# A change to a kernel

A Trainium2 kernel in Tile. Each change is traced through the code before it is run; then its result is given, and at the end why.

## The inputs

From the reference program:

~~~python
D_MODEL = 1024
BATCH = 1
SEQ = 2048
DEPTH = 1
HEAD_DIM = 64
ATT_GROUPS = ((128, 1), (512, 4), (2048, 16))
HEADS_PER_GROUP = 4
N_ATT_HEADS = HEADS_PER_GROUP * len(ATT_GROUPS)
ATT_WIDTH = N_ATT_HEADS * HEAD_DIM
ATT_MERGED = HEADS_PER_GROUP * HEAD_DIM
BLK = 128
POOL_WINDOWS = (2, 4, 8, 16)
POOL_GROUP_WIDTH = 3 * D_MODEL // 16
POOL_WIDTH = POOL_GROUP_WIDTH * len(POOL_WINDOWS)
D_FF = 4 * D_MODEL
N_IN = 3 * ATT_WIDTH + POOL_WIDTH + 2 * D_MODEL
NORM_EPS = 1e-6
ALIBI_MAX_BIAS = 8.0
kernel_name = "hybrid_dilated_attn_pool_gated_block"
_drawn_inputs = setup_inputs
def setup_inputs(seed: int = 0) -> dict:
    key = jax.random.key(seed)
    ks = jax.random.split(key, 12)
    f32 = jnp.float32
    def nrm(k, shape, fan_in):
        return jax.random.normal(k, shape, f32) * (fan_in ** -0.5)
    def gain(k, shape):
        return 1.0 + 0.02 * jax.random.normal(k, shape, f32)
    return {
        "x": jax.random.normal(ks[0], (BATCH, SEQ, D_MODEL), f32),
        "norm_mix_g": gain(ks[1], (DEPTH, D_MODEL)),
        "w_in": nrm(ks[2], (DEPTH, D_MODEL, N_IN), D_MODEL),
        "w_att_out": nrm(ks[3], (DEPTH, ATT_MERGED, D_MODEL), ATT_MERGED),
        "w_pool_grp": nrm(ks[4], (DEPTH, len(POOL_WINDOWS), POOL_GROUP_WIDTH, POOL_GROUP_WIDTH),
                          POOL_GROUP_WIDTH),
        "pool_scale": 1.0 + 0.1 * jax.random.normal(ks[5], (DEPTH, POOL_WIDTH), f32),
        "w_pool_out": nrm(ks[6], (DEPTH, POOL_WIDTH, D_MODEL), POOL_WIDTH),
        "w_out": nrm(ks[7], (DEPTH, D_MODEL, D_MODEL), D_MODEL),
        "norm_mlp_g": gain(ks[8], (DEPTH, D_MODEL)),
        "w_mlp_in": nrm(ks[9], (DEPTH, D_MODEL, D_FF), D_MODEL),
        "w_mlp_out": nrm(ks[10], (DEPTH, D_FF, D_MODEL), D_FF),
        "norm_final_g": gain(ks[11], (D_MODEL,)),
    }
def setup_inputs(seed=0):
    import zlib
    import numpy as np
    out = dict(_drawn_inputs(seed))
    spreads = {}
    factors = {'norm_mix_g': 4.755, 'norm_mlp_g': 9.392, 'norm_final_g': 8.002}
    for name, (base, spread) in spreads.items():
        noise = np.random.default_rng([zlib.crc32(name.encode()), seed]).standard_normal(out[name].shape)
        drawn = base * np.exp(spread * noise) if base else spread * noise
        out[name] = __import__('jax').numpy.asarray(drawn.astype(out[name].dtype))
    for name, factor in factors.items():
        out[name] = (out[name] * factor).astype(out[name].dtype)
    return out
~~~

## The kernel

This version passes the check below. Parts that the changes do not touch are left out, as marked.

~~~python
import math
from contextlib import ExitStack
import concourse.bass as bass
import concourse.tile as tile
from concourse import mybir
from concourse.masks import make_identity
from concourse._compat import with_exitstack
F32 = mybir.dt.float32
F32R = mybir.dt.float32r
AF = mybir.ActivationFunctionType
ALU = mybir.AluOpType
AX = mybir.AxisListType
PSUM = bass.MemoryType.PSUM
DRAM = bass.MemoryType.DRAM
P = 128
D = 1024
KD = D // P
SEQ = 2048
C = 512
NCH = SEQ // C
DFF = 4096
HD = 64
HPG = 4
NHEADS = 12
POOL_W = 768
EPS = 1e-6
MASKED = -1.0e30
SLOPES = [2.0 ** (-8.0 * (i + 1) / NHEADS) for i in range(NHEADS)]
DIL = (1, 4, 16)
POOL_SEGS = (
# ... lines 31 to 36 left out
)
H0 = 16
@with_exitstack
def trunk_kernel(ctx: ExitStack, tc, xt, w_qk, w_v, w_pz, w_grp, w_gates, w_att, w_pool, w_o, w_1, w_2, cols, out):
    nc = tc.nc
    const = ctx.enter_context(tc.tile_pool(name="const", bufs=1))
    dram = ctx.enter_context(tc.tile_pool(name="dram", bufs=1, space=DRAM))
    w_pzg_d = dram.tile([POOL_W // P, P, KD * P], F32, name="w_pzg_d")
    v_d = [dram.tile([SEQ, HPG * HD], F32, name=f"v_d{g}") for g in (1, 2)]
    o2_d = dram.tile([P, 2, SEQ], F32, name="o2_d")
    wts_d = dram.tile([NCH, 3, HPG, C], F32, name="wts_d")
    a_d = dram.tile([NCH, P, 2, C], F32, name="a_d")
    p_d = dram.tile([NCH, 6, P, C], F32, name="p_d")
    h_d = dram.tile([KD, P, SEQ], F32, name="h_d")
    ident = const.tile([P, P], F32, name="ident")
    make_identity(nc, ident)
    ones = const.tile([P, P], F32, name="ones")
    nc.vector.memset(ones, 1.0)
    colt = const.tile([P, 3 * KD + POOL_W // P], F32, name="colt")
    nc.sync.dma_start(colt, cols)
    g_mix, g_mlp, g_fin = colt[:, 0:KD], colt[:, KD:2 * KD], colt[:, 2 * KD:3 * KD]
    pscale = colt[:, 3 * KD:]
    steps = const.tile([P, 2 * P], F32, name="steps")
    nc.gpsimd.iota(steps, pattern=[[1, 2 * P]], base=-P, channel_multiplier=-1,
                   allow_small_or_imprecise_dtypes=True)
    nc.gpsimd.affine_select(steps, steps, pattern=[[-1, 2 * P]], compare_op=ALU.is_ge, fill=MASKED,
                            base=P, channel_multiplier=1)
    nc.gpsimd.affine_select(steps, steps, pattern=[[1, 2 * P]], compare_op=ALU.is_ge, fill=MASKED,
                            base=0, channel_multiplier=-1)
    inv_cnt = const.tile([P, 6, H0], F32, name="inv_cnt")
    nc.gpsimd.iota(inv_cnt, pattern=[[0, 6], [1, H0]], base=1, channel_multiplier=0,
                   allow_small_or_imprecise_dtypes=True)
    for i, segs in enumerate(POOL_SEGS):
        for p0, p1, w in segs:
            nc.vector.tensor_scalar_min(inv_cnt[p0:p1, i, :], inv_cnt[p0:p1, i, :], float(w))
    nc.vector.reciprocal(inv_cnt, inv_cnt)
    rstd = const.tile([P, SEQ], F32, name="rstd")
    rstd_col = const.tile([P, SEQ // P], F32, name="rstd_col")
    eps = const.tile([P, 1], F32, name="eps")
    nc.vector.memset(eps, EPS)
    negm2 = const.tile([P, 16 * HPG], F32, name="negm2")
    l2 = const.tile([P, 16 * HPG], F32, name="l2")
    io = ctx.enter_context(tc.tile_pool(name="io", bufs=1, reuse_waits="tile"))
    def pool_of(stack, name, **kw):
        return stack.enter_context(tc.tile_pool(name=name, bufs=1, reuse_waits="tile", **kw))
    def split_load(src, n, key, pool=None, tag="w", bufs=4, lo_on=None):
        raw = io.tile([P, n], F32, name=f"raw_{key}", tag="raw", bufs=3)
        nc.sync.dma_start(raw, src)
        hi = (pool or io).tile([P, n], F32R, name=f"hi_{key}", tag=tag + "hi", bufs=bufs)
        lo = (pool or io).tile([P, n], F32R, name=f"lo_{key}", tag=tag + "lo", bufs=bufs)
        nc.scalar.copy(hi, raw)
        (lo_on or nc.vector).tensor_sub(lo, raw, hi.bitcast(F32))
        return hi, lo
    def mm3(ps, terms):
        n = len(terms)
        for i, (lh, ll, rh, rl) in enumerate(terms):
            nc.tensor.matmul(ps, lh, rh, start=(i == 0), stop=False)
            nc.tensor.matmul(ps, lh, rl, start=False, stop=False)
            nc.tensor.matmul(ps, ll, rh, start=False, stop=(i == n - 1))
    def mm3_chunk(ps, w, u):
        (wh, wl), (uh, ul) = w, u
        mm3(ps, [(wh[:, k * P:(k + 1) * P], wl[:, k * P:(k + 1) * P], uh[k], ul[k]) for k in range(len(uh))])
    def ssq_to_rstd(pool, ps, ssq, dst, key, tags=("rs_v", "rs_y", "rs_t"), bufs=None):
        n = ssq.shape[-1]
        nc.tensor.matmul(ps, ones, ssq, start=True, stop=True)
        y = pool.tile([P, n], F32, name=f"y_{key}", tag=tags[0], bufs=bufs)
        nc.scalar.activation(y, ps, AF.Ln, scale=1.0 / D, bias=eps)
        nc.scalar.activation(y, y, AF.Exp, scale=-0.5)
        v = pool.tile([P, n], F32, name=f"var_{key}", tag=tags[1], bufs=bufs)
        nc.vector.tensor_scalar(v, ps, 1.0 / D, EPS, op0=ALU.mult, op1=ALU.add)
        t = pool.tile([P, n], F32, name=f"t_{key}", tag=tags[2], bufs=bufs)
        nc.vector.tensor_mul(t, y, y)
        nc.vector.tensor_mul(t, t, v)
        nc.vector.tensor_scalar(t, t, -0.5, 1.5, op0=ALU.mult, op1=ALU.add)
        nc.vector.tensor_mul(dst, y, t)
    def load_piece(src, key):
        t = io.tile([P, C], F32, name=f"x_{key}", tag="xk", bufs=4)
        nc.sync.dma_start(t, src)
        return t
    def load_x(c, k, key):
        return load_piece(xt[c, :, k, :], f"{key}_{k}")
    def normed(src, gain, rs, hi, lo, key, lo_on=None):
        u = io.tile([P, C], F32, name=f"u_{key}", tag="xu", bufs=2)
        nc.vector.scalar_tensor_tensor(u, src, gain, rs, op0=ALU.mult, op1=ALU.mult)
        nc.scalar.copy(hi, u)
        (lo_on or nc.vector).tensor_sub(lo, u, hi.bitcast(F32))
    xs = ExitStack()
    xpool = pool_of(xs, "xpool")
    def x_pair(key):
        return (xpool.tile([P, C], F32R, name=f"xh_{key}", tag="xh", bufs=9),
                xpool.tile([P, C], F32R, name=f"xl_{key}", tag="xl", bufs=8))
    def norm_x(c, key):
        his, los = [], []
        for k in range(KD):
            hi, lo = x_pair(f"{key}_{k}")
            normed(load_x(c, k, key), g_mix[:, k:k + 1], rstd[:, c * C:(c + 1) * C], hi, lo, f"{key}_{k}")
            his.append(hi)
            los.append(lo)
        return his, los
    def gained_x(c, key, ssq=None, pool=None):
        his, los = [], []
        for k in range(KD):
# ... lines 139 to 143 left out
            if ssq is not None:
                if k == 0:
                    nc.scalar.square(ssq, xk)
                else:
                    sq = pool.tile([P, C], F32, name=f"sq_{key}_{k}", tag="sq", bufs=2)
# ... lines 149 to 157 left out
    def ps_a1(key):
        return ps1.tile([P, C], F32, name=f"mm1_{key}", tag="mm1", bufs=8)
    folds = ExitStack()
    fold = pool_of(folds, "fold")
    for half in range(2):
        grp = fold.tile([96, 2, 2, 192], F32, name=f"grp{half}", tag="grp", bufs=2)
        nc.sync.dma_start(grp, w_grp[half])
        for quarter in range(4):
            wz = fold.tile([96, 2, 2, 256], F32, name=f"wz{half}_{quarter}", tag="wz", bufs=4)
            nc.sync.dma_start(wz, w_pz[half, quarter])
            for k in (2 * quarter, 2 * quarter + 1):
# ... lines 169 to 173 left out
                ev = fold.tile([P, 3, P], F32, name=f"pzg{half}_{k}", tag="pzg", bufs=6)
# ... lines 175 to 183 left out
    q2 = [g2pool.tile([P, 16, P], F32, name=f"q2_{hp}") for hp in range(2)]
    k2 = [g2pool.tile([P, 16, P], F32, name=f"k2_{hp}") for hp in range(2)]
    with ExitStack() as st:
        a1 = pool_of(st, "a1")
        wqk, wv = [], []
        for c in range(NCH):
            cs = slice(c * C, (c + 1) * C)
            ssq = a1.tile([P, C], F32, name=f"ssq{c}", tag="ssq", bufs=2)
# ... lines 192 to 221 left out
            for t in range(4):
                vt = a1.tile([P, 256], F32, name=f"v2n_{c}_{t}", tag="v2n", bufs=3)
# ... lines 224 to 231 left out
    def ps_mm(key):
        return psum.tile([P, C], F32, name=f"mm_{key}", tag="mm", bufs=3)
    def attn_block(g, q, ks, vs, negm, l, col, o_dst, key):
        nb = len(ks)
        W = nb * P
        st = steps[:, 2 * P - W:]
        ps_s = psum.tile([P, 2, C], F32, name=f"s_{key}", tag="s")
# ... lines 239 to 244 left out
        s = att.tile([P, HPG, 2 * P], F32, name=f"sb_{key}", tag="s", bufs=2)
# ... lines 246 to 253 left out
        ps_t = psum.tile([P, nb, C], F32, name=f"t_{key}", tag="t")
# ... lines 255 to 257 left out
        pt = att.tile([P, 2, C], F32, name=f"pt_{key}", tag="pt", bufs=2)
        nc.scalar.copy(pt[:, :nb], ps_t)
        ps_o = psum.tile([P, 2, P], F32, name=f"o_{key}", tag="o")
# ... lines 261 to 269 left out
    o2 = o2pool.tile([P, 2, SEQ], F32, name="o2")
    v2r = v_d[1].rearrange("(i r) c -> r i c", r=16)
    def attn_g2(r):
        v2 = o2pool.tile([P, 256], F32, name=f"v2_{r}", tag="v2", bufs=4)
        nc.sync.dma_start(v2, v2r[r])
        attn_block(2, [q2[hp][:, r, :] for hp in range(2)], [[k2[hp][:, r, :] for hp in range(2)]], [v2],
                   negm2, l2, r * HPG, o2.rearrange("p h (i r) -> p h r i", r=16)[:, :, r, :], f"g2_{r}")
    with ExitStack() as st:
        a2 = pool_of(st, "a2")
        zext = [a2.tile([P, H0 + C], F32, name=f"zext{n}") for n in range(6)]
        for n in range(6):
            nc.vector.memset(zext[n][:, :H0], 0.0)
        for c in range(NCH):
            u = gained_x(c, f"a2_{c}")
            for n in range(6):
# ... lines 285 to 294 left out
                pf = a2.tile([P, C], F32, name=f"pf_{c}_{n}", tag="pf", bufs=3)
# ... lines 296 to 298 left out
                while w < wmax:
                    rows = slice(min(p0 for p0, _, ww in POOL_SEGS[n] if ww > w), P)
                    s = a2.tile([P, H0 + C], F32, name=f"sum_{c}_{n}_{w}", tag="psum", bufs=2)
# ... lines 302 to 323 left out
    for c in range(NCH):
        u = xh, xl = norm_x(c, f"a3_{c}")
        ot, negm, ll = {}, {}, {}
        for g in (1, 0):
            qk = []
            for i in range(4):
# ... lines 330 to 332 left out
                t = a3p.tile([P, C], F32, name=f"qk_{c}_{g}_{i}", tag=f"q{g}" if i < 2 else f"k{g}",
# ... lines 334 to 342 left out
            for t in range(4):
# ... lines 344 to 347 left out
                vt = a3p.tile([P, 256], F32, name=f"v{g}n_{c}_{t}", tag=f"vn{g}", bufs=3 if g else 6)
# ... lines 349 to 353 left out
            if g:
                for r in range(4):
                    vt = a3p.tile([P, 256], F32, name=f"v1_{c}_{r}", tag="v1", bufs=9)
# ... lines 357 to 359 left out
            ot[g] = mg.tile([P, 2, C], F32, name=f"ot_{c}_{g}", tag=f"ot{g}", bufs=1)
            negm[g] = mg.tile([P, 4 * HPG], F32, name=f"negm_{c}_{g}", tag=f"negm{g}", bufs=2)
            ll[g] = mg.tile([P, 4 * HPG], F32, name=f"l_{c}_{g}", tag=f"l{g}", bufs=2)
# ... lines 363 to 381 left out
        nm = mg.tile([HPG, 3, C], F32, name=f"nm_{c}", tag="nm")
        lr = mg.tile([HPG, 3, C], F32, name=f"lr_{c}", tag="lr")
        for g in range(3):
            ps = psum.tile([HPG, 2, C], F32, name=f"row_{c}_{g}", tag="s")
# ... lines 386 to 399 left out
        mn = mg.tile([HPG, C], F32, name=f"mn_{c}", tag="mn")
# ... lines 401 to 410 left out
        o2c = mg.tile([P, 2, C], F32, name=f"o2c_{c}", tag="o2c")
        nc.sync.dma_start(o2c, o2_d[:, :, c * C:(c + 1) * C])
        af = mg.tile([P, 2, C], F32, name=f"af_{c}", tag="af")
        for g in range(3):
            for hp in range(2):
                wb = mg.tile([P, C], F32, name=f"wb_{c}_{g}_{hp}", tag="wb", bufs=3)
# ... lines 417 to 430 left out
    with ExitStack() as st:
        bp = pool_of(st, "b")
        psb = pool_of(st, "psb", space=PSUM)
        stats = []
        def b_stats():
            sc, sv = stats.pop()
            ssq_to_rstd(bp, ps_b(f"st{sc}"), sv, rstd[:, sc * C:(sc + 1) * C], f"h{sc}", ("sig", "mt", "sig"), 2)
        def ps_b(key):
            return psb.tile([P, C], F32, name=f"mmb_{key}", tag="mmb", bufs=8)
        def gate(c, br, e, u):
            w = split_load(w_gates[(1 - br) * KD + e], D, f"bg_{c}_{br}_{e}")
            ps = ps_b(f"bg_{c}_{br}_{e}")
            mm3_chunk(ps, w, u)
            return ps
        def pair(what, c, srcs):
            his, los = [], []
            for n, src in enumerate(srcs):
                t = load_piece(src, f"{what}_{c}_{n}")
                hi = bp.tile([P, C], F32R, name=f"{what}h_{c}_{n}", tag=what + "h", bufs=len(srcs))
                lo = bp.tile([P, C], F32R, name=f"{what}l_{c}_{n}", tag=what + "l", bufs=len(srcs))
                nc.scalar.copy(hi, t)
                nc.vector.tensor_sub(lo, t, hi.bitcast(F32))
                his.append(hi)
                los.append(lo)
            return his, los
        ahead = []
        for c in range(NCH):
# ... lines 458 to 466 left out
            for br in range(2):
                if br:
                    aa = pair("a", c, [a_d[c, :, hp] for hp in range(2)])
                for e in range(KD):
                    if e == 2 and stats:
                        b_stats()
                    ps = ahead.pop(0) if ahead else gate(c, br, e, u)
                    sig = bp.tile([P, C], F32, name=f"sig_{c}_{br}_{e}", tag="sig", bufs=2)
                    nc.scalar.activation(sig, ps, AF.Sigmoid)
                    ps2 = ps_b(f"bo_{c}_{br}_{e}")
                    if br == 0:
                        w = split_load(w_pool[e], POOL_W, f"bp_{c}_{e}")
                        mm3_chunk(ps2, w, pp)
                        m = bp.tile([P, C], F32, name=f"mf_{c}_{e}", tag="mf", bufs=KD)
                        nc.vector.tensor_mul(m, sig, ps2)
                        mf.append(m)
                    else:
# ... lines 484 to 488 left out
                        t = bp.tile([P, C], F32, name=f"mt_{c}_{e}", tag="mt", bufs=2)
                        nc.vector.tensor_mul(t, sig, ps2)
                        nc.vector.tensor_add(t, t, mf[e])
                        hi = bp.tile([P, C], F32R, name=f"mh_{c}_{e}", tag="mh", bufs=8)
                        lo = bp.tile([P, C], F32R, name=f"ml_{c}_{e}", tag="ml", bufs=8)
                        nc.scalar.copy(hi, t)
                        nc.vector.tensor_sub(lo, t, hi.bitcast(F32))
                        mh.append(hi)
                        ml.append(lo)
            if c < NCH - 1:
                ssq = bp.tile([P, C], F32, name=f"hss_{c}", tag="hss", bufs=1)
            else:
                ssq = io.tile([P, C], F32, name=f"hss_{c}", tag="xk", bufs=4)
            for e in range(KD):
                w = split_load(w_o[e], D, f"bw_{c}_{e}")
                h = bp.tile([P, C], F32, name=f"h_{c}_{e}", tag="h", bufs=3)
# ... lines 505 to 507 left out
                nc.vector.tensor_add(h, ps, h)
                nc.gpsimd.dma_start(h_d[e, :, c * C:(c + 1) * C], h)
                if e == 0:
                    nc.scalar.square(ssq, h)
                else:
                    sq = bp.tile([P, C], F32, name=f"hsq_{c}_{e}", tag="hsq", bufs=2)
                    nc.scalar.square(sq, h)
                    nc.vector.tensor_add(ssq, ssq, sq)
            stats.append((c, ssq))
    HT = SEQ // 2
    NT = HT // C
    NB = DFF // P // 2
    NF = 2
    with ExitStack() as st:
        cp = pool_of(st, "c")
        pc = pool_of(st, "psc", space=PSUM)
        def norm_half(hf):
            m = []
            for t in range(NT):
                his, los = [], []
                at = slice(hf * HT + t * C, hf * HT + (t + 1) * C)
                for k in range(KD):
                    key = f"m_{hf}_{t}_{k}"
                    if t == 0:
                        hi, lo = x_pair(key)
                    else:
                        hi = cp.tile([P, C], F32R, name=f"mh_{key}", tag="mh", bufs=KD)
                        lo = cp.tile([P, C], F32R, name=f"ml_{key}", tag="ml", bufs=KD)
                    hk = load_piece(h_d[k, :, at], f"hk_{key}")
                    normed(hk, g_mlp[:, k:k + 1], rstd[:, at], hi, lo, key, nc.gpsimd if k % 2 else None)
                    his.append(hi)
                    los.append(lo)
                m.append((his, los))
            return m
        def hidden(hf, b, m):
            fs = (2 * b, 2 * b + 1)
            w, hid = {}, {}
            order = [(f, t) for f in fs for t in range(NT)]
            if b == 0:
                order.sort(key=lambda ft: ft[1])
            for f, t in order:
                if f not in w:
                    w[f] = split_load(w_1[f], D, f"c1_{hf}_{f}")
                    hid[f] = (cp.tile([P, HT], F32R, name=f"hh_{hf}_{f}", tag="hh", bufs=4),
                              cp.tile([P, HT], F32R, name=f"hl_{hf}_{f}", tag="hl", bufs=4))
                hh, hl = hid[f]
                ts = slice(t * C, (t + 1) * C)
                ps = pc.tile([P, C], F32, name=f"z_{hf}_{f}_{t}", tag="z", bufs=4)
                mm3_chunk(ps, w[f], m[t])
                rl = cp.tile([P, C], F32, name=f"rl_{hf}_{f}_{t}", tag="rl", bufs=3)
                nc.scalar.activation(rl, ps, AF.Relu)
                nc.vector.tensor_mul(rl, rl, rl)
                nc.scalar.copy(hh[:, ts], rl)
                nc.vector.tensor_sub(hl[:, ts], rl, hh[:, ts].bitcast(F32))
            return [hid[f] for f in fs]
        def project(hf, b, hid, acc):
            t0 = hf * HT
            w2 = [split_load(w_2[f], D, f"c2_{hf}_{f}") for f in range(2 * b + 2 - len(hid), 2 * b + 2)]
            pieces = [(t * C, (t + 1) * C) for t in range(NT)]
            if len(hid) > 2:
                pieces = pieces[:-1] + [(HT - C, HT - C // 2), (HT - C // 2, HT)]
            for p0, p1 in pieces:
                ts = slice(p0, p1)
                key = f"{hf}_{b}_{p0}"
                ssq = None
                for e in range(KD):
                    es = slice(e * P, (e + 1) * P)
                    ps = pc.tile([P, C], F32, name=f"y_{key}_{e}", tag="y", bufs=4)[:, :p1 - p0]
                    mm3(ps, [(w[0][:, es], w[1][:, es], hh[:, ts], hl[:, ts]) for w, (hh, hl) in zip(w2, hid)])
                    if b == 0:
                        hk = load_piece(h_d[e, :, t0 + p0:t0 + p1], f"hr_{hf}_{p0}_{e}")
                        nc.vector.tensor_add(acc[e][:, ts], ps, hk)
                    else:
                        nc.vector.tensor_add(acc[e][:, ts], ps, acc[e][:, ts])
                    if b == NB - 1:
                        if e == 0:
                            ssq = cp.tile([P, C], F32, name=f"fss_{key}", tag="fss", bufs=2)[:, :p1 - p0]
                            nc.scalar.square(ssq, acc[e][:, ts])
                        else:
                            sq = cp.tile([P, C], F32, name=f"fsq_{key}_{e}", tag="rl", bufs=3)[:, :p1 - p0]
                            nc.scalar.square(sq, acc[e][:, ts])
                            (nc.gpsimd if hf and p1 < HT else nc.vector).tensor_add(ssq, ssq, sq)
                    if hf and e == 2 and finals:
                        final_rstd()
                if b == NB - 1:
                    finals.append((key, t0, p0, p1, ssq, acc))
                    if p1 == HT and hf:
                        final_rstd()
                    if len(scaled):
                        final_out()
        finals, scaled = [], []
        def final_rstd():
            key, t0, p0, p1, ssq, acc = finals.pop(0)
            n = p1 - p0
            rs = rstd[:, t0 + p0:t0 + p1]
            ps = pc.tile([P, C], F32, name=f"fst_{key}", tag="z", bufs=4)[:, :n]
            ssq_to_rstd(cp, ps, ssq, rs, f"f{key}", ("rl",) * 3, 3)
            if t0 and p1 < HT:
                warm = cp.tile([P, 1], F32, name=f"warm_{key}", tag="warm", bufs=1)
                nc.scalar.activation(warm, rs[:, 0:1], AF.Ln)
            scaled.append((key, t0, p0, p1, rs, acc))
        def final_out():
            key, t0, p0, p1, rs, acc = scaled.pop(0)
            n, ts = p1 - p0, slice(p0, p1)
            o, per = None, D // n if t0 else 1
            for e in range(KD):
                if e % per == 0:
                    o = (io.tile([P, D], F32, name=f"fo_{key}_{e}", tag="raw", bufs=3) if t0 else
                         cp.tile([P, C], F32, name=f"fo_{key}_{e}", tag="rl", bufs=3))
                oe = o[:, e % per * n:(e % per + 1) * n]
                if (e % 3 == 2) if p1 == HT and t0 else (e % 2 and not t0):
                    nc.scalar.mul(oe, acc[e][:, ts], g_fin[:, e:e + 1])
                    nc.gpsimd.tensor_mul(oe, oe, rs)
                else:
                    nc.vector.scalar_tensor_tensor(oe, acc[e][:, ts], g_fin[:, e:e + 1], rs,
                                                   op0=ALU.mult, op1=ALU.mult)
                if e % per == per - 1:
                    dst = out[(e + 1 - per) * P:(e + 1) * P, t0 + p0:t0 + p1].rearrange("(e p) t -> p e t", p=P)
                    nc.sync.dma_start(dst, o.rearrange("p (e t) -> p e t", e=per))
        steps_c = [(hf, b) for hf in range(2) for b in range(NB)]
        acc, m, pend = None, None, None
        for hf, b in steps_c + [(2, 0)]:
            nxt = None
            if hf < 2:
                if b == 0:
                    m = norm_half(hf)
                nxt = hidden(hf, b, m)
                if stats:
                    sc, sv = stats.pop()
                    ps = pc.tile([P, C], F32, name="st_last", tag="z", bufs=4)
                    ssq_to_rstd(cp, ps, sv, rstd[:, sc * C:(sc + 1) * C], f"h{sc}", ("rl",) * 3, 3)
            while finals:
                final_rstd()
                final_out()
            if pend is not None:
                phf, pb, hid = pend
                if (phf, pb) == (1, NB - 2):
                    pend = (hf, b, hid + nxt)
                    continue
                if pb == 0:
                    acc = [cp.tile([P, HT], F32, name=f"acc_{phf}_{e}", tag="acc", bufs=KD) for e in range(KD)]
                project(phf, pb, hid, acc)
            pend = (hf, b, nxt)
        while scaled:
            final_out()
    xs.close()
def kernel(x, norm_mix_g, w_in, w_att_out, w_pool_grp, pool_scale, w_pool_out, w_out, norm_mlp_g, w_mlp_in,
           w_mlp_out, norm_final_g):
    import numpy as np
    import concourse.bacc as bacc
    from concourse.bass_utils import run_bass_kernel_spmd
    def a(v):
        return np.asarray(v)
    def stat(w, nk=KD):
        n = w.shape[1] // P
        return np.ascontiguousarray(w.reshape(nk, P, n, P).transpose(2, 1, 0, 3).reshape(n, P, nk * P))
    x, w_in = a(x)[0], a(w_in)[0]
    xt = np.ascontiguousarray(x.reshape(NCH, C, KD, P).transpose(0, 3, 2, 1))
    qk = np.concatenate([w_in[:, o + g * 256:o + (g + 1) * 256] for g in range(3) for o in (0, 768)], axis=1)
    v = w_in[:, 1536:2304].reshape(2, 4, P, 3, 256).transpose(3, 0, 2, 1, 4).reshape(3, 2, P, D)
    pz = w_in[:, 2304:3072].T.reshape(2, 2, 2, 96, 4, 256).transpose(0, 4, 3, 1, 2, 5)
    grp = a(w_pool_grp)[0].reshape(2, 2, 2, 96, 192).transpose(0, 3, 1, 2, 4)
    watt = a(w_att_out)[0].reshape(2, P, 2, 4, P).transpose(2, 1, 3, 0, 4).reshape(2, P, D)
    cols = np.concatenate([a(g).reshape(-1, P).T for g in (norm_mix_g, norm_mlp_g, norm_final_g, pool_scale)], axis=1)
    ins = {
        "xt": xt, "w_qk": stat(qk), "w_v": v, "w_pz": pz, "w_grp": grp,
        "w_gates": stat(w_in[:, 3072:]), "w_att": watt, "w_pool": stat(a(w_pool_out)[0], 6),
        "w_o": stat(a(w_out)[0]), "w_1": stat(a(w_mlp_in)[0]), "w_2": a(w_mlp_out)[0].reshape(DFF // P, P, D),
        "cols": cols,
    }
    ins = {f"in_{n}": np.ascontiguousarray(t) for n, t in ins.items()}
    nc = bacc.Bacc("TRN2", target_bir_lowering=False, num_devices=1)
    args = [nc.dram_tensor(n, t.shape, mybir.dt.from_np(t.dtype), kind="ExternalInput").ap() for n, t in ins.items()]
    args.append(nc.dram_tensor("out_t", (D, SEQ), F32, kind="ExternalOutput").ap())
    with tile.TileContext(nc, schedule_with_timeline_sim=True) as tc:
        trunk_kernel(tc, *args)
    r = run_bass_kernel_spmd(nc, [ins], core_ids=[0])
    return np.ascontiguousarray(r.results[0]["out_t"].T)[None]
~~~

## The check

Each version is built for the chip and then run in the instruction-level simulator with its race detector on. The run must end, and the outputs must be finite and agree with the reference within bounds. A version can fail by a data race, a semaphore race, a deadlock, NaN or inf, wrong values, a read of memory that it has not written, or a refusal by the build. The simulator fills memory that was never written with NaN and refuses most reads of bytes that still belong to an earlier tile. Tile gives a tile its slot at its first write; tiles of one tag take their slots in the order in which the code first writes them, while other ready work may be reordered; a deadlock over slots is found when the kernel is built. The race detector takes semaphore waits and drains, with what follows from them, as order. Queue order serves between TensorE's matmuls and transposes, except in the row-tile case below; on another engine it does not order a compute instruction's write after an earlier compute instruction's read, whatever the distance. It also counts as data races, when nothing orders them, two engines on one PSUM bank and 32-partition quadrant, reads included; two matmuls from different row tiles of one tiling mode into one bank and quadrant; and two Pool instructions in which different Q7 cores both read or both write the same 16 partitions, the cores being counted from each operand's start partition. A wait on an engine's compute instruction covers its earlier compute instructions. Most reads of SBUF or PSUM bytes last written under another tensor's name are refused, padding included.

## Change 1, to the kernel above

~~~diff
--- before.py
+++ after.py
@@ -36,10 +36,14 @@
     ((0, 128, 16),),
 )
 H0 = 16
+NPR = DFF // P // 2
+HT = SEQ // 2
 @with_exitstack
 def trunk_kernel(ctx: ExitStack, tc, xt, w_qk, w_v, w_pz, w_grp, w_gates, w_att, w_pool, w_o, w_1, w_2, cols, out):
     nc = tc.nc
     const = ctx.enter_context(tc.tile_pool(name="const", bufs=1))
+    mixs = ExitStack()
+    mixc = mixs.enter_context(tc.tile_pool(name="mixc", bufs=1, reuse_waits="tile"))
     dram = ctx.enter_context(tc.tile_pool(name="dram", bufs=1, space=DRAM))
     w_pzg_d = dram.tile([POOL_W // P, P, KD * P], F32, name="w_pzg_d")
     v_d = [dram.tile([SEQ, HPG * HD], F32, name=f"v_d{g}") for g in (1, 2)]
@@ -48,7 +52,11 @@
     a_d = dram.tile([NCH, P, 2, C], F32, name="a_d")
     p_d = dram.tile([NCH, 6, P, C], F32, name="p_d")
     h_d = dram.tile([KD, P, SEQ], F32, name="h_d")
-    ident = const.tile([P, P], F32, name="ident")
+    hg_d = dram.tile([KD, P, SEQ], F32, name="hg_d")
+    hss_d = dram.tile([NCH, P, C], F32, name="hss_d")
+    hid_d = [[dram.tile([NPR, P, C], F32, name=f"hid_d{hf}_{i}") for i in range(5)] for hf in range(2)]
+    w2s_d = [dram.tile([NPR, P, C], F32, name=f"w2s_d{i}") for i in range(4)]
+    ident = mixc.tile([P, P], F32, name="ident")
     make_identity(nc, ident)
     ones = const.tile([P, P], F32, name="ones")
     nc.vector.memset(ones, 1.0)
@@ -56,27 +64,28 @@
     nc.sync.dma_start(colt, cols)
     g_mix, g_mlp, g_fin = colt[:, 0:KD], colt[:, KD:2 * KD], colt[:, 2 * KD:3 * KD]
     pscale = colt[:, 3 * KD:]
-    steps = const.tile([P, 2 * P], F32, name="steps")
+    steps = mixc.tile([P, 2 * P], F32, name="steps")
     nc.gpsimd.iota(steps, pattern=[[1, 2 * P]], base=-P, channel_multiplier=-1,
                    allow_small_or_imprecise_dtypes=True)
     nc.gpsimd.affine_select(steps, steps, pattern=[[-1, 2 * P]], compare_op=ALU.is_ge, fill=MASKED,
                             base=P, channel_multiplier=1)
     nc.gpsimd.affine_select(steps, steps, pattern=[[1, 2 * P]], compare_op=ALU.is_ge, fill=MASKED,
                             base=0, channel_multiplier=-1)
-    inv_cnt = const.tile([P, 6, H0], F32, name="inv_cnt")
+    inv_cnt = mixc.tile([P, 6, H0], F32, name="inv_cnt")
     nc.gpsimd.iota(inv_cnt, pattern=[[0, 6], [1, H0]], base=1, channel_multiplier=0,
                    allow_small_or_imprecise_dtypes=True)
     for i, segs in enumerate(POOL_SEGS):
         for p0, p1, w in segs:
             nc.vector.tensor_scalar_min(inv_cnt[p0:p1, i, :], inv_cnt[p0:p1, i, :], float(w))
     nc.vector.reciprocal(inv_cnt, inv_cnt)
-    rstd = const.tile([P, SEQ], F32, name="rstd")
-    rstd_col = const.tile([P, SEQ // P], F32, name="rstd_col")
+    rstd = mixc.tile([P, SEQ], F32, name="rstd")
+    rstd_col = mixc.tile([P, SEQ // P], F32, name="rstd_col")
     eps = const.tile([P, 1], F32, name="eps")
     nc.vector.memset(eps, EPS)
-    negm2 = const.tile([P, 16 * HPG], F32, name="negm2")
-    l2 = const.tile([P, 16 * HPG], F32, name="l2")
-    io = ctx.enter_context(tc.tile_pool(name="io", bufs=1, reuse_waits="tile"))
+    negm2 = mixc.tile([P, 16 * HPG], F32, name="negm2")
+    l2 = mixc.tile([P, 16 * HPG], F32, name="l2")
+    ios = ExitStack()
+    io = ios.enter_context(tc.tile_pool(name="io", bufs=1, reuse_waits="tile"))
     def pool_of(stack, name, **kw):
         return stack.enter_context(tc.tile_pool(name=name, bufs=1, reuse_waits="tile", **kw))
     def split_load(src, n, key, pool=None, tag="w", bufs=4, lo_on=None):
@@ -431,10 +440,6 @@
     with ExitStack() as st:
         bp = pool_of(st, "b")
         psb = pool_of(st, "psb", space=PSUM)
-        stats = []
-        def b_stats():
-            sc, sv = stats.pop()
-            ssq_to_rstd(bp, ps_b(f"st{sc}"), sv, rstd[:, sc * C:(sc + 1) * C], f"h{sc}", ("sig", "mt", "sig"), 2)
         def ps_b(key):
             return psb.tile([P, C], F32, name=f"mmb_{key}", tag="mmb", bufs=8)
         def gate(c, br, e, u):
@@ -468,8 +473,6 @@
                 if br:
                     aa = pair("a", c, [a_d[c, :, hp] for hp in range(2)])
                 for e in range(KD):
-                    if e == 2 and stats:
-                        b_stats()
                     ps = ahead.pop(0) if ahead else gate(c, br, e, u)
                     sig = bp.tile([P, C], F32, name=f"sig_{c}_{br}_{e}", tag="sig", bufs=2)
                     nc.scalar.activation(sig, ps, AF.Sigmoid)
@@ -495,10 +498,7 @@
                         nc.vector.tensor_sub(lo, t, hi.bitcast(F32))
                         mh.append(hi)
                         ml.append(lo)
-            if c < NCH - 1:
-                ssq = bp.tile([P, C], F32, name=f"hss_{c}", tag="hss", bufs=1)
-            else:
-                ssq = io.tile([P, C], F32, name=f"hss_{c}", tag="xk", bufs=4)
+            ssq = bp.tile([P, C], F32, name=f"hss_{c}", tag="hss", bufs=1)
             for e in range(KD):
                 w = split_load(w_o[e], D, f"bw_{c}_{e}")
                 h = bp.tile([P, C], F32, name=f"h_{c}_{e}", tag="h", bufs=3)
@@ -507,150 +507,237 @@
                 mm3_chunk(ps, w, (mh, ml))
                 nc.vector.tensor_add(h, ps, h)
                 nc.gpsimd.dma_start(h_d[e, :, c * C:(c + 1) * C], h)
+                hg = bp.tile([P, C], F32, name=f"hg_{c}_{e}", tag="hg", bufs=2)
+                nc.scalar.mul(hg, h, g_mlp[:, e:e + 1])
+                nc.gpsimd.dma_start(hg_d[e, :, c * C:(c + 1) * C], hg)
                 if e == 0:
                     nc.scalar.square(ssq, h)
                 else:
                     sq = bp.tile([P, C], F32, name=f"hsq_{c}_{e}", tag="hsq", bufs=2)
                     nc.scalar.square(sq, h)
                     nc.vector.tensor_add(ssq, ssq, sq)
-            stats.append((c, ssq))
-    HT = SEQ // 2
-    NT = HT // C
-    NB = DFF // P // 2
-    NF = 2
+            nc.gpsimd.dma_start(hss_d[c], ssq)
+    xs.close()
+    ios.close()
+    mixs.close()
+    def split(pool, src, key, tag, bufs):
+        hi = pool.tile([P, C], F32R, name=f"{tag}h_{key}", tag=tag + "h", bufs=bufs)
+        lo = pool.tile([P, C], F32R, name=f"{tag}l_{key}", tag=tag + "l", bufs=bufs)
+        nc.scalar.copy(hi, src)
+        nc.vector.tensor_sub(lo, src, hi.bitcast(F32))
+        return hi, lo
+    def mm_acc(ps, terms, start, stop):
+        n = len(terms)
+        for i, (lh, ll, rh, rl) in enumerate(terms):
+            nc.tensor.matmul(ps, lh, rh, start=start and i == 0, stop=False, skip_group_check=True)
+            nc.tensor.matmul(ps, lh, rl, start=False, stop=False, skip_group_check=True)
+            nc.tensor.matmul(ps, ll, rh, start=False, stop=stop and i == n - 1, skip_group_check=True)
+    cps = ExitStack()
+    pc = pool_of(cps, "psc", space=PSUM)
+    def ps_c(key):
+        return pc.tile([P, C], F32, name=f"z_{key}", tag="z", bufs=8)
+    KH = KD // 2
     with ExitStack() as st:
-        cp = pool_of(st, "c")
-        pc = pool_of(st, "psc", space=PSUM)
-        def norm_half(hf):
-            m = []
-            for t in range(NT):
-                his, los = [], []
-                at = slice(hf * HT + t * C, hf * HT + (t + 1) * C)
-                for k in range(KD):
-                    key = f"m_{hf}_{t}_{k}"
-                    if t == 0:
-                        hi, lo = x_pair(key)
+        cp = pool_of(st, "c1")
+        t1s, h22s, b21s = {}, {}, {}
+        def make(hf, name):
+            out = []
+            for kk in range(KH):
+                def piece(k, t, tag="hx", bufs=3):
+                    x = cp.tile([P, C], F32, name=f"{tag}_{hf}_{name}_{k}_{t}", tag=tag, bufs=bufs)
+                    nc.sync.dma_start(x, hg_d[k, :, hf * HT + t * C:hf * HT + (t + 1) * C])
+                    return x
+                if name == "B11":
+                    src = piece(kk, 0)
+                elif name == "T1":
+                    src = t1s[kk] = cp.tile([P, C], F32, name=f"tt_{hf}_{kk}", tag="tt", bufs=KH)
+                    a, b = piece(kk, 1), piece(kk, 0)
+                    nc.gpsimd.tensor_sub(src, a, b)
+                elif name == "T2":
+                    h22s[kk] = piece(kk + KH, 1, "h22", KH)
+                    src = t1s[kk]
+                    nc.gpsimd.tensor_sub(src, h22s[kk], src)
+                elif name == "B22":
+                    src = h22s[kk]
+                elif name == "T3":
+                    src = h22s[kk]
+                    nc.gpsimd.tensor_sub(src, src, piece(kk, 1))
+                elif name == "B21":
+                    src = b21s[kk] = piece(kk + KH, 0)
+                else:
+                    src = t1s[kk]
+                    nc.vector.tensor_sub(src, b21s[kk], src)
+                out.append(split(cp, src, f"{hf}_{kk}", "m" + name, KH))
+            return out
+        def w2_sums(j):
+            raw = []
+            for f in (2 * j, 2 * j + 1):
+                r = cp.tile([P, D], F32, name=f"r2_{f}", tag="raw", bufs=RAWB)
+                nc.sync.dma_start(r, w_2[f])
+                raw.append(r)
+            a11, a21, a12, a22 = (r[:, i * C:(i + 1) * C] for r in raw for i in range(2))
+            for i, s in enumerate(sums(a11, a12, a21, a22, f"2_{j}")):
+                nc.gpsimd.dma_start(w2s_d[i][j], s)
+        def sums(a11, a12, a21, a22, key):
+            s1, s2, s3, s4 = (cp.tile([P, C], F32, name=f"s{i}_{key}", tag="s", bufs=SB) for i in range(1, 5))
+            nc.gpsimd.tensor_add(s1, a21, a22)
+            nc.gpsimd.tensor_sub(s2, s1, a11)
+            nc.gpsimd.tensor_sub(s4, a12, s2)
+            nc.gpsimd.tensor_sub(s3, a11, a21)
+            return s1, s2, s3, s4
+        RAWB, SB, WB, ZB = 4, 5, 5, 12
+        ORDER1 = ("A11 B11 b", "S1 T1 c", "S2 T2 b", "S4 B22 c", "S3 T3 b", "A12 B21 a", "A22 T4 b")
+        MADE = ("B11", "T1", "T2", "B22", "T3", "B21", "T4")
+        for hf in range(2):
+            m = {}
+            for cpl in range(NPR // 2):
+                js = (2 * cpl, 2 * cpl + 1)
+                w, bank, mid = {}, {}, {}
+                for j in js:
+                    raw = []
+                    for f in (2 * j, 2 * j + 1):
+                        r = cp.tile([P, D], F32, name=f"r1_{hf}_{f}", tag="raw", bufs=RAWB)
+                        nc.sync.dma_start(r, w_1[f])
+                        raw.append(r)
+                    a11, a12, a21, a22 = (r[:, i * C:(i + 1) * C] for r in raw for i in range(2))
+                    s1, s2, s3, s4 = sums(a11, a12, a21, a22, f"1_{hf}_{j}")
+                    w[j] = {"A11": a11, "A12": a12, "A22": a22, "S1": s1, "S2": s2, "S3": s3, "S4": s4}
+                for n, step in enumerate(ORDER1):
+                    a, b, bk = step.split()
+                    if cpl == 0:
+                        for name in ((b,) if n else ("B11",)):
+                            m[name] = make(hf, name)
+                    for j in js:
+                        key = f"{hf}_{j}"
+                        wh, wl = split(cp, w[j][a], f"{key}_{a}", "w", WB)
+                        first = (j, bk) not in bank
+                        if first:
+                            bank[j, bk] = ps_c(f"{key}_{bk}")
+                        ps = bank[j, bk]
+                        mm_acc(ps, [(wh[:, k * P:(k + 1) * P], wl[:, k * P:(k + 1) * P], *m[b][k])
+                                    for k in range(KH)], first, True)
+                        def new(what):
+                            return cp.tile([P, C], F32, name=f"z{what}_{key}", tag="zz", bufs=ZB)
+                        def relu2(t):
+                            nc.vector.scalar_tensor_tensor(t, t, 0.0, t, op0=ALU.max, op1=ALU.mult)
+                        if n in (0, 1, 2):
+                            t = mid[j, a] = new(a)
+                            nc.scalar.copy(t, ps)
+                        elif n < 6:
+                            t = mid[j, {3: "S2", 4: "S1", 5: "A11"}[n]]
+                            nc.vector.tensor_add(t, ps, t)
+                            relu2(t)
+                        else:
+                            t = mid[j, "C21"] = new("c21")
+                            nc.scalar.activation(t, ps, AF.Relu)
+                            nc.scalar.square(t, t)
+                        put = lambda i, t: nc.gpsimd.dma_start(hid_d[hf][i][j], t)
+                        c11, c12, c22 = (mid.get((j, x)) for x in ("A11", "S2", "S1"))
+                        if n == 4:
+                            put(2, c22)
+                            t = new("t3")
+                            nc.gpsimd.tensor_sub(t, c22, c12)
+                            put(4, t)
+                        elif n == 5:
+                            put(0, c11)
+                            nc.gpsimd.tensor_sub(c12, c12, c11)
+                            put(3, c12)
+                        elif n == 6:
+                            put(1, t)
+                w2_sums(hf * (NPR // 2) + cpl)
+    with ExitStack() as st:
+        cp = pool_of(st, "c2")
+        ORDER2 = ("A11 B11 b", "A12 B21 a", "S2 T2 b", "S1 T1 c", "S3 T3 b", "S4 B22 c", "A22 T4 b")
+        LAST = 4
+        def weights(name, j, hf):
+            r = cp.tile([P, C], F32, name=f"r2_{hf}_{name}_{j}", tag="raw", bufs=4)
+            if name[0] == "A":
+                f, e = 2 * j + (name[2] == "2"), int(name[1]) - 1
+                nc.sync.dma_start(r, w_2[f, :, e * C:(e + 1) * C])
+            else:
+                nc.sync.dma_start(r, w2s_d[int(name[1]) - 1][j])
+            return split(cp, r, f"{hf}_{name}_{j}", "w", 3)
+        def finish(hf, t, ys, r2):
+            at = slice(hf * HT + t * C, hf * HT + (t + 1) * C)
+            key = f"{hf}_{t}"
+            ssq = cp.tile([P, C], F32, name=f"fss_{key}", tag="fss", bufs=2)
+            for e in range(KD):
+                last = hf and t == 0 and e >= KD // 2
+                on = nc.vector if last else nc.gpsimd
+                h = cp.tile([P, C], F32, name=f"hr_{key}_{e}", tag="hr", bufs=3)
+                nc.sync.dma_start(h, h_d[e, :, at])
+                on.tensor_mul(ys[e], ys[e], r2)
+                on.tensor_add(ys[e], ys[e], h)
+                if e == 0:
+                    nc.scalar.square(ssq, ys[e])
+                else:
+                    sq = cp.tile([P, C], F32, name=f"fsq_{key}_{e}", tag="fsq", bufs=4)
+                    nc.scalar.square(sq, ys[e])
+                    nc.vector.tensor_add(ssq, ssq, sq)
+            rs = cp.tile([P, C], F32, name=f"frs_{key}", tag="frs", bufs=1)
+            ssq_to_rstd(cp, ps_c(f"fst_{key}"), ssq, rs, f"f{key}", ("fsq", "fsq", "fsq"), 4)
+            for e in range(KD):
+                nc.vector.scalar_tensor_tensor(ys[e], ys[e], g_fin[:, e:e + 1], rs, op0=ALU.mult, op1=ALU.mult)
+                nc.sync.dma_start(out[e * P:(e + 1) * P, at], ys[e])
+        for hf in range(2):
+            r2s = []
+            for t in range(2):
+                s = cp.tile([P, C], F32, name=f"hss_{hf}_{t}", tag="fss", bufs=2)
+                nc.sync.dma_start(s, hss_d[2 * hf + t])
+                r2 = cp.tile([P, C], F32, name=f"r2_{hf}_{t}", tag="r2", bufs=3)
+                ssq_to_rstd(cp, ps_c(f"st_{hf}_{t}"), s, r2, f"h{hf}_{t}", ("fsq", "fsq", "fsq"), 4)
+                nc.vector.tensor_mul(r2, r2, r2)
+                r2s.append(r2)
+            bank, res, acc = {}, {}, {}
+            for n, step in enumerate(ORDER2):
+                a, b, bk = step.split()
+                first = n in (0, 1, 3)
+                if first:
+                    bank[bk] = [ps_c(f"{hf}_{n}_{e}") for e in range(4)]
+                ps = bank[bk]
+                def load(i, j, tag, bufs):
+                    x = cp.tile([P, C], F32, name=f"x_{hf}_{n}_{j}_{i}", tag=tag, bufs=bufs)
+                    nc.sync.dma_start(x, hid_d[hf][i][j])
+                    return x
+                def operands(j):
+                    w = weights(a, j, hf)
+                    if b == "B11":
+                        src = load(0, j, "xs", 4)
+                    elif b == "B21":
+                        src = res[b, j] = load(1, j, "res", 3 * NPR)
+                    elif b == "T2":
+                        res["T1", j] = load(3, j, "res", 3 * NPR)
+                        res["B22", j] = load(2, j, "res", 3 * NPR)
+                        src = cp.tile([P, C], F32, name=f"t2_{hf}_{j}", tag="t2", bufs=3)
+                        nc.vector.tensor_sub(src, res["B22", j], res["T1", j])
+                        nc.gpsimd.tensor_sub(res["B21", j], res["B21", j], src)
+                    elif b == "T3":
+                        src = load(4, j, "xs", 4)
                     else:
-                        hi = cp.tile([P, C], F32R, name=f"mh_{key}", tag="mh", bufs=KD)
-                        lo = cp.tile([P, C], F32R, name=f"ml_{key}", tag="ml", bufs=KD)
-                    hk = load_piece(h_d[k, :, at], f"hk_{key}")
-                    normed(hk, g_mlp[:, k:k + 1], rstd[:, at], hi, lo, key, nc.gpsimd if k % 2 else None)
-                    his.append(hi)
-                    los.append(lo)
-                m.append((his, los))
-            return m
-        def hidden(hf, b, m):
-            fs = (2 * b, 2 * b + 1)
-            w, hid = {}, {}
-            order = [(f, t) for f in fs for t in range(NT)]
-            if b == 0:
-                order.sort(key=lambda ft: ft[1])
-            for f, t in order:
-                if f not in w:
-                    w[f] = split_load(w_1[f], D, f"c1_{hf}_{f}")
-                    hid[f] = (cp.tile([P, HT], F32R, name=f"hh_{hf}_{f}", tag="hh", bufs=4),
-                              cp.tile([P, HT], F32R, name=f"hl_{hf}_{f}", tag="hl", bufs=4))
-                hh, hl = hid[f]
-                ts = slice(t * C, (t + 1) * C)
-                ps = pc.tile([P, C], F32, name=f"z_{hf}_{f}_{t}", tag="z", bufs=4)
-                mm3_chunk(ps, w[f], m[t])
-                rl = cp.tile([P, C], F32, name=f"rl_{hf}_{f}_{t}", tag="rl", bufs=3)
-                nc.scalar.activation(rl, ps, AF.Relu)
-                nc.vector.tensor_mul(rl, rl, rl)
-                nc.scalar.copy(hh[:, ts], rl)
-                nc.vector.tensor_sub(hl[:, ts], rl, hh[:, ts].bitcast(F32))
-            return [hid[f] for f in fs]
-        def project(hf, b, hid, acc):
-            t0 = hf * HT
-            w2 = [split_load(w_2[f], D, f"c2_{hf}_{f}") for f in range(2 * b + 2 - len(hid), 2 * b + 2)]
-            pieces = [(t * C, (t + 1) * C) for t in range(NT)]
-            if len(hid) > 2:
-                pieces = pieces[:-1] + [(HT - C, HT - C // 2), (HT - C // 2, HT)]
-            for p0, p1 in pieces:
-                ts = slice(p0, p1)
-                key = f"{hf}_{b}_{p0}"
-                ssq = None
-                for e in range(KD):
+                        src = res["B21" if b == "T4" else b, j]
+                    return w, split(cp, src, f"{hf}_{b}_{j}", "x", 3)
+                def step_mm(e, j, ops):
+                    (wh, wl), (xh, xl) = ops
                     es = slice(e * P, (e + 1) * P)
-                    ps = pc.tile([P, C], F32, name=f"y_{key}_{e}", tag="y", bufs=4)[:, :p1 - p0]
-                    mm3(ps, [(w[0][:, es], w[1][:, es], hh[:, ts], hl[:, ts]) for w, (hh, hl) in zip(w2, hid)])
-                    if b == 0:
-                        hk = load_piece(h_d[e, :, t0 + p0:t0 + p1], f"hr_{hf}_{p0}_{e}")
-                        nc.vector.tensor_add(acc[e][:, ts], ps, hk)
+                    mm_acc(ps[e], [(wh[:, es], wl[:, es], xh, xl)], first and j == 0, j == NPR - 1)
+                for j in range(NPR):
+                    ops = operands(j)
+                    for e in range(4):
+                        step_mm(e, j, ops)
+                for e in range(4):
+                    if n in (0, 2, 3):
+                        acc[n, e] = t = cp.tile([P, C], F32, name=f"y_{hf}_{n}_{e}", tag="acc", bufs=16)
+                        nc.scalar.copy(t, ps[e])
+                    elif n < 6:
+                        t = acc[{1: 0, 4: 3, 5: 2}[n], e]
+                        nc.vector.tensor_add(t, ps[e], t)
                     else:
-                        nc.vector.tensor_add(acc[e][:, ts], ps, acc[e][:, ts])
-                    if b == NB - 1:
-                        if e == 0:
-                            ssq = cp.tile([P, C], F32, name=f"fss_{key}", tag="fss", bufs=2)[:, :p1 - p0]
-                            nc.scalar.square(ssq, acc[e][:, ts])
-                        else:
-                            sq = cp.tile([P, C], F32, name=f"fsq_{key}_{e}", tag="rl", bufs=3)[:, :p1 - p0]
-                            nc.scalar.square(sq, acc[e][:, ts])
-                            (nc.gpsimd if hf and p1 < HT else nc.vector).tensor_add(ssq, ssq, sq)
-                    if hf and e == 2 and finals:
-                        final_rstd()
-                if b == NB - 1:
-                    finals.append((key, t0, p0, p1, ssq, acc))
-                    if p1 == HT and hf:
-                        final_rstd()
-                    if len(scaled):
-                        final_out()
-        finals, scaled = [], []
-        def final_rstd():
-            key, t0, p0, p1, ssq, acc = finals.pop(0)
-            n = p1 - p0
-            rs = rstd[:, t0 + p0:t0 + p1]
-            ps = pc.tile([P, C], F32, name=f"fst_{key}", tag="z", bufs=4)[:, :n]
-            ssq_to_rstd(cp, ps, ssq, rs, f"f{key}", ("rl",) * 3, 3)
-            if t0 and p1 < HT:
-                warm = cp.tile([P, 1], F32, name=f"warm_{key}", tag="warm", bufs=1)
-                nc.scalar.activation(warm, rs[:, 0:1], AF.Ln)
-            scaled.append((key, t0, p0, p1, rs, acc))
-        def final_out():
-            key, t0, p0, p1, rs, acc = scaled.pop(0)
-            n, ts = p1 - p0, slice(p0, p1)
-            o, per = None, D // n if t0 else 1
-            for e in range(KD):
-                if e % per == 0:
-                    o = (io.tile([P, D], F32, name=f"fo_{key}_{e}", tag="raw", bufs=3) if t0 else
-                         cp.tile([P, C], F32, name=f"fo_{key}_{e}", tag="rl", bufs=3))
-                oe = o[:, e % per * n:(e % per + 1) * n]
-                if (e % 3 == 2) if p1 == HT and t0 else (e % 2 and not t0):
-                    nc.scalar.mul(oe, acc[e][:, ts], g_fin[:, e:e + 1])
-                    nc.gpsimd.tensor_mul(oe, oe, rs)
-                else:
-                    nc.vector.scalar_tensor_tensor(oe, acc[e][:, ts], g_fin[:, e:e + 1], rs,
-                                                   op0=ALU.mult, op1=ALU.mult)
-                if e % per == per - 1:
-                    dst = out[(e + 1 - per) * P:(e + 1) * P, t0 + p0:t0 + p1].rearrange("(e p) t -> p e t", p=P)
-                    nc.sync.dma_start(dst, o.rearrange("p (e t) -> p e t", e=per))
-        steps_c = [(hf, b) for hf in range(2) for b in range(NB)]
-        acc, m, pend = None, None, None
-        for hf, b in steps_c + [(2, 0)]:
-            nxt = None
-            if hf < 2:
-                if b == 0:
-                    m = norm_half(hf)
-                nxt = hidden(hf, b, m)
-                if stats:
-                    sc, sv = stats.pop()
-                    ps = pc.tile([P, C], F32, name="st_last", tag="z", bufs=4)
-                    ssq_to_rstd(cp, ps, sv, rstd[:, sc * C:(sc + 1) * C], f"h{sc}", ("rl",) * 3, 3)
-            while finals:
-                final_rstd()
-                final_out()
-            if pend is not None:
-                phf, pb, hid = pend
-                if (phf, pb) == (1, NB - 2):
-                    pend = (hf, b, hid + nxt)
-                    continue
-                if pb == 0:
-                    acc = [cp.tile([P, HT], F32, name=f"acc_{phf}_{e}", tag="acc", bufs=KD) for e in range(KD)]
-                project(phf, pb, hid, acc)
-            pend = (hf, b, nxt)
-        while scaled:
-            final_out()
-    xs.close()
+                        acc[n, e] = t = cp.tile([P, C], F32, name=f"y_{hf}_{n}_{e}", tag="acc", bufs=16)
+                        nc.vector.tensor_copy(t, ps[e])
+                if n == 5:
+                    finish(hf, 1, [acc[2, e] for e in range(4)] + [acc[3, e] for e in range(4)], r2s[1])
+            finish(hf, 0, [acc[0, e] for e in range(4)] + [acc[6, e] for e in range(4)], r2s[0])
+    cps.close()
 def kernel(x, norm_mix_g, w_in, w_att_out, w_pool_grp, pool_scale, w_pool_out, w_out, norm_mlp_g, w_mlp_in,
            w_mlp_out, norm_final_g):
     import numpy as np
~~~

### Trace

1. Hunks in order.
 - Constants: `NPR` = 16 and `HT` = 1024 become module names.
 - Pools: a new pool `mixc` takes ident, steps, inv_cnt, rstd, rstd_col, negm2 and l2. `io` moves to its own stack `ios`.
 - DRAM: adds `hg_d`, `hss_d`, `hid_d` (2×5 tiles) and `w2s_d` (4 tiles).
 - Phase B: `b_stats` goes, `hss` is always in `bp`, and a tile `hg` (2 buffers) plus DMAs to `hg_d` and `hss_d` are added.
 - MLP: replaced by two phases (`c1`, `c2`) that multiply 2×2 blocks with seven products. PSUM tag `z` has 8 banks.

2. Pool lifetimes. SBUF pools open as const, mixc, io, xpool. The close order is `xs.close()`, `ios.close()`, `mixs.close()`, innermost first; the `dram` pool between them is another space. Does later code use a closed tile? It reads `ones`, `eps`, `colt` (g_fin), all still in `const`. `rstd` and `io` are not read after. Closed.

3. Phase B. `b_stats` used to rewrite `rstd` with the MLP statistics; those now travel as `hss_d[c]`, and phase 2 recomputes them. `ssq` has one buffer: chunk 1's `nc.scalar.square(ssq, h)` takes its slot after chunk 0's DMA. `hg` is written by ScalarE before its DMA. Space in bytes, from printed tags: mixc plus const 11324; io 56 KiB (raw 12, w 32, xk 8, xu 4); xpool 34 KiB; bp 104 KiB (sig 4, mf 16, mt 4, m 32, hss 2, h 6, hsq 4, a 8, p 24, hg 4). The sum is 198656 + 11324 = 209980. The Trainium skill's SBUF page gives about 208 KiB usable. It fits by about 2,800, unless an unseen line adds a tag.

4. Space in c1: hx 6, tt 8, h22 8, seven m-pairs 7×2×4×2 = 112, raw 16, s 10, w 20, zz 24: 204 KiB = 208896 bytes. Const is 636 bytes, below 800 when padded. The total, about 209.7 thousand, is under about 212,800. Space in c2: raw 8, w 12, fss 4, hr 6, fsq 8, frs 2, r2 6, xs 8, res 96, t2 6, x 12, acc 32: 200 KiB. Both fit.

5. Algebra of phase 1. `w_1[f]` holds k-blocks 0–3 then 4–7, so f=2j gives a11, a12 and f=2j+1 gives a21, a22. B11 is (k low, t0), T1 = B12−B11, T2 = B22−T1, T3 = B22−B12, and T4 = `tensor_sub(src, b21s[kk], src)` = B21−T2. Bank b: A11·B11, then +S2·T2, +S3·T3, +A22·T4. Bank c: S1·T1, then +S4·B22. At n=3, mid S2 + c = C12; at n=4, mid S1 + b = C22; at n=5, mid A11 + A12·B21 = C11; at n=6, b = C21, the sign of T4 being B21−T2. All four agree with Winograd's form.

6. Is reading a bank and adding to it later sound? `first` starts the group only on a new tile; later products use start=False. The PSUM page of the Trainium skill says a matmul without `first_mm` adds where the bit is set, and ScalarE or VectorE accesses do not change the bits. Each tile is a full 2 KiB bank, so no other group's start clears it. The n=2 matmul follows the n=0 copy as a tracked write after read. Sound.

7. Normalisation. `hg` omits rstd; relu(r·z)² = r²·relu(z)², since r is positive and per token. `finish` multiplies by r2 = rstd², with `r2s[1]` for t=1 and `r2s[0]` for t=0, then adds h. Correct.

8. Hidden stores. n=4 puts C22 and C22−C12 (c12 already squared at n=3). n=5 puts C11, then overwrites c12 with C12−C11 after the n=4 read. n=6 puts C21. Slots 0..4 are thus B11, B21, B22, T1, T3. Phase 2 loads 0, 1, 3+2, 4 under these meanings. Rows j=0..15 are all written by 8 couples of two. `w2_sums(hf*8+cpl)` covers 0..15.

9. Phase 2. `w_2[2j]` gives a11, a21 and `w_2[2j+1]` gives a12, a22; `weights` selects accordingly. Does n=1 replace bank b? Its bank is "a", so no. acc[0] gets P1+P2, acc[2] gets U2+(P5+P3), acc[3] gets P5+U3, acc[6] is U3+P4. T4 is made in place at n=2 after B21 was split at n=1. `finish` pairs acc 2,3 with t=1 and acc 0,6 with t=0. Correct.

10. Slots: tag `hx` has 3 buffers, but `b21s[kk] = piece(kk + KH, 0)` holds four pieces until T4. Does the fourth load hang? It waits for b21s[0], last read by T4's `tensor_sub` for kk=0. That subtraction needs only b21s[0] and t1s[0] (T2, already split). It rewrites t1s[0], so it takes no new slot, and needs neither the fourth piece nor any n=5 matmul. As ready work it may run ahead, and then the fourth load proceeds. No cycle.

11. Tag `s`: 5 buffers for 8 tiles per couple. First-write order is s1, s2, s4, s3 of j0, then s1 of j1. j1's s2 waits for the split of j0's S1 (third `w` pair of 5, no matmul needed). j1's s4 and s3 can take the slots of j1's s1, free after the fourth pair, and of j0's S2, the fifth pair. The eventual `w` waits are on matmuls whose operands exist: A11 j0 then A11 j1. Each split needed comes before its waiter's use, so it advances. Raw: w2's two tiles wait for the A12 reads of j0 and j1 at n=5; the next couple waits on the A22 reads at n=6 and on w2. zz: 10 per couple in 12.

12. PSUM and phase 2 slots. Phase 1 takes 6 banks per couple, the next b's use two free ones, then the next c's can take the banks of this couple's c's, last read at n=3. In phase 2, b and a hold 8; c waits for a, consumed at n=1; `fst` comes after c is read at n=5. res is 16+32 = 48 per half; acc is 16 per half; fsq holds y, v, t in 4. Second-half tiles wait only on earlier code.

13. Engines. GpSimd operands are all SBUF at partition 0, over 128 partitions. VectorE adds take one PSUM input. ScalarE copies from PSUM are fp32. DRAM tiles are written before they are read, by tracked names. The error growth of one level is small beside fp32 with three-term products, though the bounds are not printed.

14. Weighing: no fault found. The riskiest access is the fourth B21 load in `hx`, closed by `nc.vector.tensor_sub(src, b21s[kk], src)`, which frees the first piece independently. Remaining doubt lies in that reordering, in phase B's 3 KB margin and in the numerical bounds. The forecast is a pass.

Verdict before the run: it passes the check (chance of passing: 80 in 100).

### Result

The version passed the check. It also gave the right result on a Trainium2 chip.

## Why change 1 passed

A near version deadlocked:

~~~text
DeadlockException: Deadlock detected!
Tile hx_0_T3_0_1_12752 (needed by I-12753, InstDMACopy from kernel.py::548) is waiting for a slot of tag 'hx' of pool 'c1' (bufs=4); all of that tag's slots are held by hx_0_T2_4_1_12636, hx_0_T2_5_1_12643, hx_0_T2_6_1_12650, hx_0_T2_7_1_12657.
Tile wh_0_2_A11_12992 (needed by I-12994, InstTensorCopy from kernel.py::526) is waiting for a slot of tag 'wh' of pool 'c1' (bufs=6); all of that tag's slots are held by wh_0_0_A12_12848, wh_0_0_A22_12912, wh_0_0_S3_12780, wh_0_1_A12_12870, wh_0_1_A22_12932, wh_0_1_S3_12802.
[cut]
~~~

From that version to this one (the hunks that bear on the fault; 3 others are left out):

~~~diff
--- before.py
+++ after.py
@@ -544,6 +544,6 @@
             out = []
             for kk in range(KH):
-                def piece(k, t):
-                    x = cp.tile([P, C], F32, name=f"hx_{hf}_{name}_{k}_{t}", tag="hx", bufs=HX)
+                def piece(k, t, tag="hx", bufs=3):
+                    x = cp.tile([P, C], F32, name=f"{tag}_{hf}_{name}_{k}_{t}", tag=tag, bufs=bufs)
                     nc.sync.dma_start(x, hg_d[k, :, hf * HT + t * C:hf * HT + (t + 1) * C])
                     return x
@@ -555,5 +555,5 @@
                     nc.gpsimd.tensor_sub(src, a, b)
                 elif name == "T2":
-                    h22s[kk] = piece(kk + KH, 1)
+                    h22s[kk] = piece(kk + KH, 1, "h22", KH)
                     src = t1s[kk]
                     nc.gpsimd.tensor_sub(src, h22s[kk], src)
~~~

The riskiest place is the set of slots in `c1` that hold the four high-k pieces between T2 and T3. In `make`, T2 keeps `h22s[kk]`; B22 splits it, and T3 runs `nc.gpsimd.tensor_sub(src, src, piece(kk, 1))` on it. Each must therefore stay alive until its own T3 subtraction and split, so all four are still held when T3 makes its first load under `hx`.

The line `h22s[kk] = piece(kk + KH, 1, "h22", KH)` gives them their own tag with 4 slots (KH = 8 // 2), so `hx` is free for T3.

The near version put them in `hx` with 4 slots. Its message names `hx_0_T3_0_1` waiting while `hx_0_T2_4_1` to `hx_0_T2_7_1` hold every slot. The first holder's last readers are T3's subtraction and the split after it, both of which need the waiting load: a cycle. The `wh` wait is likely a consequence, since the S3 splits among its holders wait for matmuls on T3.

The three `hx` slots still serve four B21 pieces, because T4's `nc.vector.tensor_sub(src, b21s[kk], src)` for kk = 0 needs neither the fourth piece nor a new slot.

The rule comes from the message and the code: a slot is freed only after its tile's last access.

The trace in hindsight. The forecast was right. Step 10 decided it: it cleared the four B21 pieces in three `hx` slots, and the successful build agrees. It left unexamined the neighbouring hazard that the near run shows, `h22s` held through T3; no step mentions why those pieces have their own tag, beyond the 8 KiB in step 4.

Step 11 is false in "5 buffers for 8 tiles per couple": `w2_sums` also calls `sums`, so there are 4 + 4 + 4 = 12. The two w1 sets make 8; the w2 set follows them and no matmul reads it, so no cycle arises. The same step's "no matmul needed" holds for the first couple only: a couple makes 14 `w` pairs in 5 slots, so in later couples that split waits for earlier matmuls, whose operands exist.

The sums of steps 3 and 4 recount. The result settles the space margin, the reordering in step 10 and the bounds left open in steps 13 and 14.

To carry over. When a change keeps loaded tiles alive across later loads, count, per tag, the tiles still awaiting a reader against `bufs`, and check whether that reader itself needs a new slot of the same tag. Give such tiles a tag of their own, or confirm that the freeing reader can run without the waiting load.
